# Attention operands stored as full-width hi/lo tiles, with row-split score matmuls that handle two heads (or two maps) per step, and slot tags re-budgeted

A Trainium2 kernel in Tile, reviewed for correctness before it was run.

## The reference

~~~python
import math
import jax, jax.numpy as jnp
from jax import lax
import numpy as np
D_MODEL = 1024
BATCH = 1
SEQ = 1024
DEPTH = 1
CHUNK = 64
BLOCK_Q = 128
SB_HEADS = 8
SB_HEAD_DIM = 64
SB_WIDTH = SB_HEADS * SB_HEAD_DIM
DIFF_HEADS = 4
DIFF_HEAD_DIM = 64
DIFF_WIDTH = DIFF_HEADS * 2 * DIFF_HEAD_DIM
REL_BUCKETS = 32
REL_MAX_DIST = 128
D_FF = 4 * D_MODEL
N_BRANCHES = 2
IN_COLS = 3 * SB_WIDTH + 3 * DIFF_WIDTH + N_BRANCHES * D_MODEL
NORM_EPS = 1e-6
kernel_name = "hybrid_stickbreak_diffattn_block"
def rms_norm(x, g):
    xf = x.astype(jnp.float32)
    y = xf * lax.rsqrt(jnp.mean(xf * xf, axis=-1, keepdims=True) + NORM_EPS)
    return (y * g.astype(jnp.float32)).astype(x.dtype)
def t5_bucket(rel):
    half = REL_BUCKETS // 2
    max_exact = half // 2
    ret = jnp.where(rel > 0, half, 0)
    n = jnp.abs(rel)
    nf = jnp.maximum(n, 1).astype(jnp.float32)
    large = max_exact + (jnp.log(nf / max_exact) / math.log(REL_MAX_DIST / max_exact)
                         * (half - max_exact)).astype(jnp.int32)
    large = jnp.minimum(large, half - 1)
    return ret + jnp.where(n < max_exact, n, large)
def to_blocks(t):
    b, s, h, d = t.shape
    return t.reshape(b, s // BLOCK_Q, BLOCK_Q, h, d).transpose(1, 0, 3, 2, 4)
def from_blocks(t):
    nb, b, h, q, d = t.shape
    return t.transpose(1, 0, 3, 2, 4).reshape(b, nb * q, h * d)
def stick_breaking_attention(q, k, v):
    seq = q.shape[1]
    scale = SB_HEAD_DIM ** -0.5
    kh = k.transpose(0, 2, 1, 3)
    vh = v.transpose(0, 2, 1, 3)
    k_pos = jnp.arange(seq, dtype=jnp.int32)
    q_pos = k_pos.reshape(seq // BLOCK_Q, BLOCK_Q)
    def block(args):
        qb, qp = args
        z = jnp.einsum('bhqd,bhkd->bhqk', qb, kh).astype(jnp.float32) * scale
        causal = k_pos[None, :] < qp[:, None]
        log_beta = jax.nn.log_sigmoid(z)
        log_one_minus = jnp.where(causal, jax.nn.log_sigmoid(-z), 0.0)
        shifted = jnp.concatenate([log_one_minus[..., 1:], jnp.zeros_like(log_one_minus[..., :1])], axis=-1)
        tail = lax.cumsum(shifted, axis=shifted.ndim - 1, reverse=True)
        w = jnp.where(causal, jnp.exp(log_beta + tail), 0.0)
        return jnp.einsum('bhqk,bhkd->bhqd', w.astype(vh.dtype), vh)
    out = lax.map(block, (to_blocks(q), q_pos))
    return from_blocks(out)
def differential_attention(q1, q2, k1, k2, v, lam, rel_bias):
    seq = q1.shape[1]
    scale = DIFF_HEAD_DIM ** -0.5
    k1h = k1.transpose(0, 2, 1, 3)
    k2h = k2.transpose(0, 2, 1, 3)
    vh = v.transpose(0, 2, 1, 3)
    k_pos = jnp.arange(seq, dtype=jnp.int32)
    q_pos = k_pos.reshape(seq // BLOCK_Q, BLOCK_Q)
    neg = jnp.finfo(jnp.float32).min
    table = rel_bias.astype(jnp.float32)
    def block(args):
        q1b, q2b, qp = args
        allowed = k_pos[None, :] < (qp[:, None] // CHUNK + 1) * CHUNK
        bias = jnp.transpose(table[t5_bucket(k_pos[None, :] - qp[:, None])], (2, 0, 1))
        def probs(qb, kh):
            s = jnp.einsum('bhqd,bhkd->bhqk', qb, kh).astype(jnp.float32) * scale + bias
            return jax.nn.softmax(jnp.where(allowed, s, neg), axis=-1)
        a = probs(q1b, k1h) - lam * probs(q2b, k2h)
        return jnp.einsum('bhqk,bhkd->bhqd', a.astype(vh.dtype), vh)
    out = lax.map(block, (to_blocks(q1), to_blocks(q2), q_pos))
    nb, b, h, q, d = out.shape
    return out.transpose(1, 0, 3, 2, 4).reshape(b, nb * q, h, d)
def setup_inputs(seed: int = 0) -> dict:
    key = jax.random.key(seed)
    ks = jax.random.split(key, 20)
    f32 = jnp.float32
    def w(k, shape, fan_in):
        return jax.random.normal(k, shape, f32) * (fan_in ** -0.5)
    def gain(k, shape):
        return 1.0 + 0.02 * jax.random.normal(k, shape, f32)
    return {
        "x": jax.random.normal(ks[0], (BATCH, SEQ, D_MODEL), f32),
        "w_in": w(ks[1], (DEPTH, D_MODEL, IN_COLS), D_MODEL),
        "w_sb_out": w(ks[2], (DEPTH, SB_WIDTH, D_MODEL), SB_WIDTH),
        "w_diff_out": w(ks[3], (DEPTH, DIFF_WIDTH, D_MODEL), DIFF_WIDTH),
        "w_o": w(ks[4], (DEPTH, D_MODEL, D_MODEL), D_MODEL),
        "lambda_q1": 0.1 * jax.random.normal(ks[5], (DEPTH, DIFF_HEAD_DIM), f32),
        "lambda_k1": 0.1 * jax.random.normal(ks[6], (DEPTH, DIFF_HEAD_DIM), f32),
        "lambda_q2": 0.1 * jax.random.normal(ks[7], (DEPTH, DIFF_HEAD_DIM), f32),
        "lambda_k2": 0.1 * jax.random.normal(ks[8], (DEPTH, DIFF_HEAD_DIM), f32),
        "w_subln": gain(ks[9], (DEPTH, 2 * DIFF_HEAD_DIM)),
        "rel_bias": 0.5 * jax.random.normal(ks[10], (REL_BUCKETS, DIFF_HEADS), f32),
        "g_pre_mix": gain(ks[11], (DEPTH, D_MODEL)),
        "g_post_mix": gain(ks[12], (DEPTH, D_MODEL)),
        "g_pre_mlp": gain(ks[13], (DEPTH, D_MODEL)),
        "g_post_mlp": gain(ks[14], (DEPTH, D_MODEL)),
        "w_up": w(ks[15], (DEPTH, D_MODEL, D_FF), D_MODEL),
        "w_down": w(ks[16], (DEPTH, D_FF, D_MODEL), D_FF),
    }
def reference(x, w_in, w_sb_out, w_diff_out, w_o, lambda_q1, lambda_k1, lambda_q2, lambda_k2,
              w_subln, rel_bias, g_pre_mix, g_post_mix, g_pre_mlp, g_post_mlp, w_up, w_down):
    b, s, _ = x.shape
    for l in range(DEPTH):
        h = rms_norm(x, g_pre_mix[l])
        proj = h @ w_in[l]
        c0 = 3 * SB_WIDTH
        c1 = c0 + 3 * DIFF_WIDTH
        sb_q, sb_k, sb_v = jnp.split(proj[..., :c0], 3, axis=-1)
        d_q, d_k, d_v = jnp.split(proj[..., c0:c1], 3, axis=-1)
        gates = jax.nn.sigmoid(proj[..., c1:].astype(jnp.float32)).astype(x.dtype)
        gate_sb, gate_diff = jnp.split(gates, N_BRANCHES, axis=-1)
        sb_shape = (b, s, SB_HEADS, SB_HEAD_DIM)
        y_sb = stick_breaking_attention(sb_q.reshape(sb_shape), sb_k.reshape(sb_shape), sb_v.reshape(sb_shape))
        d_q = d_q.reshape(b, s, DIFF_HEADS, 2, DIFF_HEAD_DIM)
        d_k = d_k.reshape(b, s, DIFF_HEADS, 2, DIFF_HEAD_DIM)
        d_v = d_v.reshape(b, s, DIFF_HEADS, 2 * DIFF_HEAD_DIM)
        lam_init = 0.8 - 0.6 * math.exp(-0.3 * l)
        lam = (jnp.exp(jnp.sum(lambda_q1[l].astype(jnp.float32) * lambda_k1[l].astype(jnp.float32)))
               - jnp.exp(jnp.sum(lambda_q2[l].astype(jnp.float32) * lambda_k2[l].astype(jnp.float32)))
               + lam_init)
        y_diff = differential_attention(d_q[..., 0, :], d_q[..., 1, :], d_k[..., 0, :], d_k[..., 1, :],
                                        d_v, lam, rel_bias)
        y_diff = (rms_norm(y_diff, w_subln[l]) * (1.0 - lam_init)).reshape(b, s, DIFF_WIDTH)
        merged = gate_sb * (y_sb @ w_sb_out[l]) + gate_diff * (y_diff @ w_diff_out[l])
        x = x + rms_norm(merged @ w_o[l], g_post_mix[l])
        h = rms_norm(x, g_pre_mlp[l])
        u = jnp.square(jax.nn.relu(h @ w_up[l]))
        x = x + rms_norm(u @ w_down[l], g_post_mlp[l])
    return x
_drawn_inputs = setup_inputs
def setup_inputs(seed=0):
    import zlib
    import numpy as np
    out = dict(_drawn_inputs(seed))
    spreads = {}
    factors = {'lambda_q1': 64.0,
     'w_subln': 4.401,
     'g_post_mix': 10.551,
     'g_pre_mlp': 12.679,
     'g_post_mlp': 18.233}
    for name, (base, spread) in spreads.items():
        noise = np.random.default_rng([zlib.crc32(name.encode()), seed]).standard_normal(out[name].shape)
        drawn = base * np.exp(spread * noise) if base else spread * noise
        out[name] = __import__('jax').numpy.asarray(drawn.astype(out[name].dtype))
    for name, factor in factors.items():
        out[name] = (out[name] * factor).astype(out[name].dtype)
    return out
~~~

## The kernel before

This version passed the check below.

Parts that the change does not touch are left out, as marked.

~~~python
from contextlib import ExitStack
from functools import partial
import concourse.bass as bass
import concourse.tile as tile
from concourse import mybir
from concourse.masks import make_identity
from concourse._compat import with_exitstack
F32 = mybir.dt.float32
F32R = mybir.dt.float32r
AF = mybir.ActivationFunctionType
ALU = mybir.AluOpType
PSUM = bass.MemoryType.PSUM
DRAM = bass.MemoryType.DRAM
P = 128
S = 1024
D = 1024
NK = D // P
NT = S // P
HALF = 512
N_SB = 4
N_DIFF = 4
DH = 64
SCALE = DH ** -0.5
EPS = 1e-6
ROOT = D ** -0.5
LAM_INIT = 0.2
BIG = 3.0e38
NREL = 1152
DFF = 4096
NF = DFF // P
ORDER = (3, 1, 2, 0)
GATES = [range(0, 2), range(2, 2), range(2, 4), range(4, 4), range(4, 6), range(6, 6), range(6, 8), range(8, 8)]
SBQ, SBK, DFQ, DFK, GATE = 0, 4, 12, 16, 24
@with_exitstack
def hybrid_block_kernel(
# ... lines 36 to 38 left out
    w_in: bass.AP,
    w_v: bass.AP,
    w_mix: bass.AP,
    w_o: bass.AP,
# ... lines 43 to 51 left out
):
    nc = tc.nc
    cpool = ctx.enter_context(tc.tile_pool(name="cpool", bufs=1))
    stream = ctx.enter_context(tc.tile_pool(name="stream", bufs=2))
    big = ctx.enter_context(tc.tile_pool(name="big", bufs=16))
    dram = ctx.enter_context(tc.tile_pool(name="dram", bufs=1, space=DRAM))
    ps = ctx.enter_context(tc.tile_pool(name="ps", bufs=1, space=PSUM))
    def acc_tile(name):
        return ps.tile([P, HALF], F32, tag="acc", name=name, bufs=2)
    def tr_tile(name):
        return ps.tile([P, HALF], F32, tag="tr", name=name, bufs=2)
    turn = [0]
    def any_tile(name, tags=("acc", "sc", "av")):
        turn[0] += 1
        return ps.tile([P, HALF], F32, tag=tags[turn[0] % len(tags)], name=name, bufs=2)
    def f32(ap):
        return ap.bitcast(F32)
    def big_tile(name, dt=F32R):
        return big.tile([P, S], dt, tag="big", name=name)
    def big_pair(name):
        return big.tile([P, 2, HALF], F32R, tag="big", name=name)
    def tmp_tile(name):
        return stream.tile([P, HALF], F32, tag="tmp", name=name, bufs=1)
    def load_split(src, name, hi=None, lo=None):
        raw = stream.tile([P, S], F32, tag="raw", name=f"raw_{name}")
        nc.sync.dma_start(out=raw, in_=src)
        if hi is None:
            hi = stream.tile([P, S], F32R, tag="w", name=f"hi_{name}", bufs=4)
            lo = stream.tile([P, S], F32R, tag="w", name=f"lo_{name}", bufs=4)
        nc.scalar.copy(hi, raw)
        nc.vector.tensor_tensor(lo, raw, f32(hi), op=ALU.subtract)
        return hi, lo
    def mean_square(x, junk, accum):
        nc.scalar.activation(junk, x, AF.Square, scale=ROOT, accum_out=accum)
    def rstd_of(ms, pool, name):
        r = pool.tile([P, 1], F32, tag="rstd", name=f"rstd_{name}", bufs=4)
        if len(ms) == 1:
            nc.gpsimd.tensor_scalar(r, ms[0], EPS, 0.0, op0=ALU.add, op1=ALU.add)
        else:
            nc.gpsimd.tensor_scalar(r, ms[0], ms[1], EPS, op0=ALU.add, op1=ALU.add)
        nc.gpsimd.tensor_tensor(r, r, neg_half, op=ALU.pow)
        return r
    ident = cpool.tile([P, P], F32, name="ident")
    make_identity(nc, ident)
    neg_half = cpool.tile([P, 1], F32, name="neg_half")
    nc.gpsimd.memset(neg_half, -0.5)
    ones = cpool.tile([P, P], F32R, name="ones")
    nc.gpsimd.memset(f32(ones), 1.0)
    y_dram = [dram.tile([P, 2, S], F32, name=f"y_dram{u}") for u in range(N_SB + N_DIFF)]
    gate_dram = dram.tile([2 * NK, P, S], F32, name="gate_dram")
    x2_dram = dram.tile([S, D], F32, name="x2_dram")
    h_dram = [[dram.tile([P, 4, HALF], F32, name=f"h_dram{j}{c}") for c in range(2)] for j in range(2)]
    s_dram = {
        name: [dram.tile([P, 2, HALF], F32, name=f"s_dram{name}{i}") for i in range(NF // 4)]
        for name in ("A11", "A12", "A22", "S1", "S2", "S3", "S4")
    }
    bias_dram = dram.tile([N_DIFF, NREL], F32, name="bias_dram")
    bias_rows = dram.tile([N_DIFF, P, NREL], F32, name="bias_rows")
    g_pre_mix = cpool.tile([P, NK], F32, name="g_pre_mix")
    subln = cpool.tile([P, 1], F32, name="subln")
    def load_constants():
        nc.sync.dma_start(out=g_pre_mix, in_=g_cols)
        nc.sync.dma_start(out=subln, in_=w_subln)
        nc.vector.tensor_scalar_mul(subln, subln, 1.0 - LAM_INIT)
    with ExitStack() as actx:
        pa = actx.enter_context(tc.tile_pool(name="pa", bufs=2))
        h_hi = [big_tile(f"h_hi{k}") for k in range(NK)]
        h_lo = [big_tile(f"h_lo{k}") for k in range(NK)]
        def normalised(c):
            xs = []
            for t in range(4 * c, 4 * c + 4):
                if t == 6:
                    last = pa.tile([P, 2, D], F32, tag="v", name="x_67", bufs=3)
                if t < 6:
                    xt = pa.tile([P, D], F32, tag="big_s" if t < 4 else "kh", name=f"x_{t}", bufs=4)
                else:
                    xt = last[:, t - 6, :]
                nc.sync.dma_start(out=xt, in_=x[t * P:(t + 1) * P, :])
                junk = pa.tile([P, D], F32, tag="bias", name=f"junk_{t}", bufs=1)
                ssq = pa.tile([P, 1], F32, tag="ssq", name=f"ssq_{t}", bufs=4)
                mean_square(xt, junk, ssq)
                r = rstd_of([ssq], pa, f"x{t}")
                nc.vector.tensor_scalar_mul(xt, xt, r)
                xs.append(xt)
            return xs
        def transpose_h(c, xs):
            for k in range(NK):
                tr = any_tile(f"trx_{c}_{k}", ("tr", "sc", "av"))
                for j in range(4):
                    nc.tensor.transpose(tr[:, j * P:(j + 1) * P], xs[j][:, k * P:(k + 1) * P], ident)
                cs = slice(c * HALF, (c + 1) * HALF)
                g = g_pre_mix[:, k:k + 1]
                nc.scalar.activation(h_hi[k][:, cs], tr, AF.Copy, scale=g)
                nc.vector.scalar_tensor_tensor(
                    h_lo[k][:, cs], tr, g, f32(h_hi[k][:, cs]), op0=ALU.mult, op1=ALU.subtract
                )
        early = {}
        def project(blk, name, done):
            w_hi, w_lo = early.pop(name, None) or load_split(w_in[blk], name)
            for c in range(2):
                acc = acc_tile(f"acc_{name}_{c}")
                cs = slice(c * HALF, (c + 1) * HALF)
                for k in range(NK):
                    ks = slice(k * P, (k + 1) * P)
                    nc.tensor.matmul(acc, w_hi[:, ks], h_hi[k][:, cs], start=(k == 0), stop=False)
                    nc.tensor.matmul(acc, w_hi[:, ks], h_lo[k][:, cs], start=False, stop=False)
                    nc.tensor.matmul(acc, w_lo[:, ks], h_hi[k][:, cs], start=False, stop=(k == NK - 1))
                done(c, cs, acc)
                yield
        LO, HI = slice(0, DH), slice(DH, P)
        def project_q(blk, name, scale, qs):
            qs += [pa.tile([P, S], F32R, tag="qs", name=f"qs_{name}_{a}", bufs=4) for a in range(2)]
            def done(c, cs, acc):
                for a, (own, other) in enumerate(((LO, HI), (HI, LO))):
                    nc.scalar.activation(qs[a][own, cs], acc[own], AF.Copy, scale=scale)
                    nc.vector.scalar_tensor_tensor(
                        qs[a][other, cs], acc[own], scale, f32(qs[a][own, cs]),
                        op0=ALU.mult, op1=ALU.subtract,
                    )
            yield from project(blk, name, done)
        def project_k(blk, name, kh, kl):
            kh += [pa.tile([P, S], F32R, tag="kh", name=f"kh_{name}_{a}", bufs=4) for a in range(2)]
            kl += [pa.tile([P, S], F32R, tag="kl", name=f"kl_{name}_{a}", bufs=4) for a in range(2)]
            def done(c, cs, acc):
                for a, own in enumerate((LO, HI)):
                    nc.scalar.copy(kh[a][own, cs], acc[own])
                    nc.vector.tensor_tensor(kl[a][own, cs], acc[own], f32(kh[a][own, cs]), op=ALU.subtract)
            yield from project(blk, name, done)
            for a, (own, other) in enumerate(((LO, HI), (HI, LO))):
                nc.sync.dma_start(out=f32(kh[a][other]), in_=f32(kh[a][own]))
                nc.sync.dma_start(out=f32(kl[a][other]), in_=f32(kl[a][own]))
        def project_v(grp, name, diff, vs):
            parts = early.pop(name, None) or [load_split(w_v[2 * grp + i], f"{name}_{i}") for i in range(2)]
            vs += [pa.tile([P, NT, 2 * P], F32R, tag="v", name=f"v_{name}_{u}", bufs=3) for u in range(2)]
            for t in range(NT):
                acc = any_tile(f"acc_{name}_{t}") if name == "sbv0" else acc_tile(f"acc_{name}_{t}")
                ts = slice(t * P, (t + 1) * P)
                for k in range(NK):
                    w_hi, w_lo = parts[k // 4]
                    ks = slice((k % 4) * 256, (k % 4 + 1) * 256)
                    nc.tensor.matmul(acc[:, :256], h_hi[k][:, ts], w_hi[:, ks], start=(k == 0), stop=False)
                    nc.tensor.matmul(acc[:, :256], h_hi[k][:, ts], w_lo[:, ks], start=False, stop=False)
                    nc.tensor.matmul(acc[:, :256], h_lo[k][:, ts], w_hi[:, ks], start=False, stop=(k == NK - 1))
                for u in range(2):
                    src = acc[:, u * P:(u + 1) * P]
                    if diff:
                        hi, lo = vs[u][:, t, 0:P], vs[u][:, t, P:2 * P]
                    else:
                        v4 = vs[u][:, t, :].rearrange("p (a l d) -> p a l d", a=2, l=2)
                        hi, lo = v4[:, :, 0, :], v4[:, :, 1, :]
                        src = src.rearrange("p (a d) -> p a d", a=2)
                    nc.scalar.copy(hi, src)
                    nc.vector.tensor_tensor(lo, src, f32(hi), op=ALU.subtract)
                if t % 2:
                    yield
        def scores(qs, kh, kl, qt, c0, c1, name):
            z = ps.tile([P, HALF], F32, tag="sc", name=name, bufs=2)
            q = qs[:, qt * P:(qt + 1) * P]
            nc.tensor.matmul(z[:, :c1 - c0], q, kh[:, c0:c1], start=True, stop=False)
            nc.tensor.matmul(z[:, :c1 - c0], q, kl[:, c0:c1], start=False, stop=True)
            return z[:, :c1 - c0]
        def score_tile(qt, name):
            if qt < 4:
                return pa.tile([P, HALF], F32, tag="small_s", name=name, bufs=4)
            return pa.tile([P, S], F32, tag="big_s", name=name, bufs=4)
        def chunks(n):
            return [(c, min(c + HALF, n)) for c in range(0, n, HALF)]
        def transposed(w, j, name):
            for g in range(j + 1):
                tr = tr_tile(f"tr_{name}_{g}")
                cols = [(2 * g, 0), (2 * g, 1)]
                cols += [(2 * g + 1, 0), (2 * g + 1, 1)] if g < j else [(2 * g + 1, 1)]
                for i, (kb, qi) in enumerate(cols):
                    nc.tensor.transpose(
                        tr[:, i * P:(i + 1) * P], w[qi][:, kb * P:(kb + 1) * P], ident
                    )
                n = len(cols) * P
                hi = pa.tile([P, HALF], F32R, tag="wt_hi", name=f"wth_{name}_{g}", bufs=2)
                lo = pa.tile([P, HALF], F32R, tag="wt_lo", name=f"wtl_{name}_{g}", bufs=2)
                nc.scalar.copy(hi[:, :n], tr[:, :n])
                nc.vector.tensor_tensor(lo[:, :n], tr[:, :n], f32(hi[:, :n]), op=ALU.subtract)
                yield 2 * g, slice(0, 256), hi[:, 0:256], lo[:, 0:256]
                if g < j:
                    yield 2 * g + 1, slice(0, 256), hi[:, 256:512], lo[:, 256:512]
                else:
                    yield 2 * g + 1, slice(P, 256), hi[:, 256:384], lo[:, 256:384]
        def finish_sb(u, a, j, w, v):
            av = ps.tile([P, HALF], F32, tag="av", name=f"av_{u}_{a}_{j}", bufs=2)
            for kb, qc, hi, lo in transposed(w, j, f"sb{u}_{a}_{j}"):
                st = v[:, kb, a * P:(a + 1) * P]
                nc.tensor.matmul(av[:, qc], st, hi, start=(kb == 0), stop=False)
                nc.tensor.matmul(av[:, qc], st, lo, start=False, stop=(kb == 2 * j + 1))
            part = pa.tile([P, 256], F32, tag="part", name=f"part_{u}_{a}_{j}", bufs=4)[LO]
            nc.scalar.copy(part, av[HI, 0:256])
            nc.vector.tensor_tensor(part, av[LO, 0:256], part, op=ALU.add)
            yt = pa.tile([P, 2, 256], F32R, tag="yt", name=f"yt_{u}_{a}_{j}")
            nc.scalar.copy(yt[LO, 0, :], part)
            nc.vector.tensor_tensor(yt[LO, 1, :], part, f32(yt[LO, 0, :]), op=ALU.subtract)
            nc.sync.dma_start(
                out=y_dram[u][a * DH:(a + 1) * DH, :, j * 256:(j + 1) * 256], in_=f32(yt[LO])
            )
        def steps_sb(u, qs, kh, kl, v):
            for a in range(2):
                for j in ORDER:
                    w = []
                    for qt in (2 * j, 2 * j + 1):
                        nk = (qt + 1) * P
                        name = f"{u}_{a}_{qt}"
                        beta, rest = score_tile(qt, f"beta_{name}"), score_tile(qt, f"rest_{name}")
                        for c0, c1 in chunks(nk):
                            z = scores(qs[a], kh[a], kl[a], qt, c0, c1, f"z_{name}_{c0}")
                            nc.scalar.activation(rest[:, c0:c1], z, AF.Sigmoid, scale=-1.0)
                            last_sigmoid[0] = nc.scalar.activation(beta[:, c0:c1], z, AF.Sigmoid)
                        dg = slice(nk - P, nk)
                        for tl, fill in ((rest, 1.0), (beta, 0.0)):
                            nc.gpsimd.affine_select(
                                tl[:, dg], tl[:, dg], pattern=[[-1, P]], compare_op=ALU.is_gt,
                                fill=fill, base=0, channel_multiplier=1,
                            )
                        back = rest[:, nk - 1::-1]
                        nc.vector.tensor_tensor_scan(back, back, back, 1.0, op0=ALU.mult, op1=ALU.bypass)
                        nc.vector.tensor_tensor(
                            beta[:, :nk - 1], beta[:, :nk - 1], rest[:, 1:nk], op=ALU.mult
                        )
                        w.append(beta)
                    yield 4 * j + 3, partial(finish_sb, u, a, j, w, v)
        def finish_diff(h, j, w, v):
            av = ps.tile([P, HALF], F32, tag="av", name=f"avd_{h}_{j}", bufs=2)[:, 0:256]
            for kb, qc, hi, lo in transposed(w, j, f"df{h}_{j}"):
                nc.tensor.matmul(av[:, qc], v[:, kb, 0:P], hi, start=(kb == 0), stop=False)
                nc.tensor.matmul(av[:, qc], v[:, kb, 0:P], lo, start=False, stop=False)
                nc.tensor.matmul(av[:, qc], v[:, kb, P:2 * P], hi, start=False, stop=(kb == 2 * j + 1))
            yt, sq, r, w = (
                pa.tile([P, 256], F32, tag="part", name=f"{n}_{h}_{j}", bufs=4) for n in ("y", "sq", "r", "w")
            )
            nc.scalar.copy(yt, av)
            nc.scalar.activation(sq, yt, AF.Square)
            both = pa.tile([P, 2, 256], F32R, tag="yt", name=f"sqp_{h}_{j}")
            nc.scalar.copy(both[:, 0, :], sq)
            nc.vector.tensor_tensor(both[:, 1, :], sq, f32(both[:, 0, :]), op=ALU.subtract)
            ss = ps.tile([P, HALF], F32, tag="av", name=f"ss_{h}_{j}", bufs=2)[:, 0:256]
            nc.tensor.matmul(ss, ones, both[:, 0, :], start=True, stop=False)
            nc.tensor.matmul(ss, ones, both[:, 1, :], start=False, stop=True)
            nc.vector.tensor_scalar(sq, ss, 1.0 / P, EPS, op0=ALU.mult, op1=ALU.add)
            nc.scalar.activation(r, sq, AF.Ln)
            nc.scalar.activation(r, r, AF.Exp, scale=-0.5)
            nc.vector.tensor_mul(sq, sq, r)
            nc.vector.scalar_tensor_tensor(w, sq, -0.5, r, op0=ALU.mult, op1=ALU.mult)
            nc.vector.scalar_tensor_tensor(w, w, 1.5, r, op0=ALU.add, op1=ALU.mult)
            nc.vector.scalar_tensor_tensor(yt, yt, subln, w, op0=ALU.mult, op1=ALU.mult)
            both = pa.tile([P, 2, 256], F32R, tag="yt", name=f"yp_{h}_{j}")
            nc.scalar.copy(both[:, 0, :], yt)
            nc.vector.tensor_tensor(both[:, 1, :], yt, f32(both[:, 0, :]), op=ALU.subtract)
            nc.sync.dma_start(out=y_dram[N_SB + h][:, :, j * 256:(j + 1) * 256], in_=f32(both))
        def steps_diff(h, qs, kh, kl, v):
            bias = pa.tile([P, S], F32, tag="bias", name=f"bias_{h}", bufs=1)
            nc.sync.dma_start(
                out=bias, in_=bass.AP(bias_rows.tensor, h * P * NREL + P - 1, [[NREL - 1, P], [1, S]])
            )
            nc.gpsimd.memset(bias[0:DH, S - DH:S], BIG)
            for j in ORDER:
                w = []
                for qt in (2 * j, 2 * j + 1):
                    nk = (qt + 1) * P
                    probs = []
                    sums = pa.tile([P, 2], F32, tag="sums", name=f"sums_{h}_{qt}", bufs=4)
                    for m in range(2):
                        name = f"{h}_{m}_{qt}"
                        s = score_tile(qt, f"s_{name}")
                        low = None
                        for c0, c1 in chunks(nk):
                            z = scores(qs[m], kh[m], kl[m], qt, c0, c1, f"z_{name}_{c0}")
                            prev, low = low, pa.tile([P, 1], F32, tag="low", name=f"low_{name}_{c0}", bufs=6)
                            nc.vector.tensor_tensor_reduce(
                                out=s[:, c0:c1], in0=z, in1=bias[:, S - nk + c0:S - nk + c1],
                                scale=1.0, scalar=BIG if prev is None else prev,
                                op0=ALU.add, op1=ALU.min, accum_out=low,
                            )
                        e = nc.scalar.activation(
                            s[:, :nk], s[:, :nk], AF.Exp, bias=low, scale=-1.0,
                            accum_out=sums[:, m:m + 1],
                        )
                        after_sigmoids(e)
                        probs.append(s)
                    nc.vector.reciprocal(sums, sums)
                    nc.vector.tensor_mul(sums[:, 1:2], sums[:, 1:2], lam)
                    p1, p2 = probs
                    nc.vector.tensor_scalar_mul(p2[:, :nk], p2[:, :nk], sums[:, 1:2])
                    nc.vector.scalar_tensor_tensor(
                        p1[:, :nk], p1[:, :nk], sums[:, 0:1], p2[:, :nk], op0=ALU.mult, op1=ALU.subtract
                    )
                    w.append(p1)
                yield 4 * j + 3, partial(finish_diff, h, j, w, v)
        last_sigmoid = [None]
        def after(ins, first):
            tc.add_manual_dep(
# ... lines 348 to 354 left out
        def setup_bias():
            tbl = pa.tile([32, N_DIFF], F32, tag="tbl", name="tbl", bufs=1)
            nc.sync.dma_start(out=tbl, in_=rel_bias)
            for c in range(3):
                cs = slice(c * 384, (c + 1) * 384)
                oh = pa.tile([32, 384], F32, tag="wt_hi" if c < 2 else "wt_lo", name=f"oh_{c}")
                nc.sync.dma_start(out=oh, in_=onehot[:, cs])
                bp = acc_tile(f"bp_{c}")
                nc.tensor.matmul(bp[:N_DIFF, :384], tbl, oh, start=True, stop=True)
                bvec = pa.tile([N_DIFF, 384], F32, tag="yt", name=f"bvec_{c}")
                nc.vector.tensor_scalar_mul(bvec, bp[:N_DIFF, :384], -1.0)
                nc.sync.dma_start(out=bias_dram[:, cs], in_=bvec)
            for h in range(N_DIFF):
                nc.sync.dma_start(out=bias_rows[h], in_=bias_dram[h:h + 1, :].broadcast_to([P, NREL]))
        def setup_lam():
            l4 = pa.tile([P, 4, DH], F32, tag="big_s", name="l4", bufs=4)
            nc.sync.dma_start(out=l4, in_=lam4.broadcast_to([P, 4, DH]))
            dots = cpool.tile([P, 2], F32, name="dots")
            prod = pa.tile([P, 2, DH], F32, tag="small_s", name="prod", bufs=4)
            nc.vector.tensor_mul(prod, l4[:, 0:2], l4[:, 2:4])
            nc.vector.reduce_sum(dots, prod, axis=mybir.AxisListType.X)
            after_sigmoids(nc.scalar.activation(dots, dots, AF.Exp))
            lam = cpool.tile([P, 1], F32, name="lam")
            nc.vector.tensor_tensor(lam, dots[:, 0:1], dots[:, 1:2], op=ALU.subtract)
            nc.vector.tensor_scalar_add(lam, lam, LAM_INIT)
            return lam
        def gate(b):
            def done(c, cs, acc):
                gt = tmp_tile(f"gt_{b}_{c}")
                nc.any.tensor_copy(gt, acc)
                nc.sync.dma_start(out=gate_dram[b, :, cs], in_=gt)
            yield from project(GATE + b, f"gate{b}", done)
        vs, operands = {}, {}
        def prepare(u):
            h = u % N_SB
            qblk, kblk, scale, name, diff = (
                (SBQ, SBK, SCALE, "sb", False) if u < N_SB else (DFQ, DFK, -SCALE, "df", True)
            )
            qs, kh, kl = [], [], []
            yield from project_q(qblk + h, f"{name}q{h}", scale, qs)
            yield from project_k(kblk + h, f"{name}k{h}", kh, kl)
            if u % 2 == 0:
                pair = []
                yield from project_v(u // 2, f"{name}v{h}", diff, pair)
                vs[u], vs[u + 1] = pair
            operands[u] = (qs, kh, kl, vs[u])
        n_units = N_SB + N_DIFF
        def fill(u, gates):
            if u + 1 < n_units:
                yield from prepare(u + 1)
            for b in gates:
                yield from gate(b)
        xs = normalised(0)
        load_constants()
        early["sbq0"] = load_split(w_in[SBQ], "sbq0")
        transpose_h(0, xs)
        early["sbk0"] = load_split(w_in[SBK], "sbk0")
        qs, kh, kl, pair = [], [], [], []
        parts = [project_q(SBQ, "sbq0", SCALE, qs), project_k(SBK, "sbk0", kh, kl), project_v(0, "sbv0", False, pair)]
        early["sbv0"] = [
            load_split(
                w_v[i], f"sbv0_{i}", *(pa.tile([P, S], F32R, tag=n, name=f"{n}_sbv0_{i}", bufs=4) for n in ("qs", "kl"))
            ) for i in range(2)
        ]
        xs = normalised(1)
        next(parts[0])
        for i in (1, 2, 2):
            next(parts[i])
        transpose_h(1, xs)
        for part in parts:
            for _ in part:
                pass
        operands[0] = (qs, kh, kl, pair[0])
        vs[1] = pair[1]
        setup_bias()
        waiting = None
        for u in range(n_units):
            if u == N_SB:
                tables.append(nc.scalar.preload_act_table_set("natural_log_exp_and_others"))
                after(tables[0], last_sigmoid[0])
                lam = setup_lam()
            filler, done, cost = fill(u, GATES[u]), 0, 0
            size = 2 * len(GATES[u]) + (0 if u + 1 == n_units else 4 if u % 2 == 0 else 8)
            total = 36 * (2 if u < N_SB else 1)
            for weight, finish in (steps_sb(u, *operands[u]) if u < N_SB else steps_diff(u - N_SB, *operands[u])):
                if waiting is not None:
                    waiting()
                waiting = finish
                cost += weight
                while done * total < cost * size:
                    next(filler, None)
                    done += 1
            for _ in filler:
                pass
        waiting()
        for b in range(GATES[-1].stop, 2 * NK):
            for _ in gate(b):
                pass
        def load_gate(b, i):
            g = pa.tile([P, S], F32, tag="big_s", name=f"g_{b}_{i}", bufs=4)
            nc.sync.dma_start(out=g, in_=gate_dram[i * NK + b])
            nc.scalar.activation(g, g, AF.Sigmoid)
            return g
        y = []
        for u in range(N_SB + N_DIFF):
            if u < 6:
                tag = ("qs", "kh", "kl")[u % 3]
                parts = [pa.tile([P, S], F32R, tag=tag, name=f"y{u}_{p}", bufs=4) for p in range(2)]
            else:
                both = pa.tile([P, 2, S], F32R, tag="v", name=f"y{u}", bufs=3)
                parts = [both[:, p, :] for p in range(2)]
            for p in range(2):
                nc.sync.dma_start(out=f32(parts[p]), in_=y_dram[u][:, p, :])
            y.append(parts)
        m_hi = [[None] * (NK // 2), [None] * (NK // 2)]
        m_lo = [[None] * (NK // 2), [None] * (NK // 2)]
        for b in range(NK):
            w_hi, w_lo = load_split(w_mix[b], f"mix{b}")
            g = [load_gate(b, i) for i in range(2)]
            accs = [[any_tile(f"mix{b}_{i}_{c}") for c in range(2)] for i in range(2)]
            for k in range(NK):
                i, ks = k // 4, slice(k * P, (k + 1) * P)
                y_hi, y_lo = y[k]
                for st, mv, first, last in ((w_hi, y_hi, True, False), (w_hi, y_lo, False, False), (w_lo, y_hi, False, True)):
                    for c in range(2):
                        cs = slice(c * HALF, (c + 1) * HALF)
                        nc.tensor.matmul(
                            accs[i][c], st[:, ks], mv[:, cs],
                            start=(first and k % 4 == 0), stop=(last and k % 4 == 3),
                        )
            for c in range(2):
                cs = slice(c * HALF, (c + 1) * HALF)
                if b % 2 == 0:
                    m_hi[c][b // 2] = big_pair(f"m_hi{c}_{b}")
                    m_lo[c][b // 2] = big_pair(f"m_lo{c}_{b}")
                hi, lo = m_hi[c][b // 2][:, b % 2, :], m_lo[c][b // 2][:, b % 2, :]
                for i in range(2):
                    nc.vector.tensor_mul(g[i][:, cs], accs[i][c], g[i][:, cs])
                m = g[0][:, cs]
                nc.vector.tensor_add(m, m, g[1][:, cs])
                nc.scalar.copy(hi, m)
                nc.vector.tensor_tensor(lo, m, f32(hi), op=ALU.subtract)
    pb = ctx.enter_context(tc.tile_pool(name="pb", bufs=2))
    def page(name, shape=None, dt=F32R):
        return pb.tile(shape or [P, S], dt, tag="page", name=name, bufs=24)
    def pair_page(name, dt=F32R):
        return page(name, [P, 2, HALF], dt)
    def wide(name, dt=F32):
        return stream.tile([P, 2, HALF], dt, tag="w", name=name, bufs=4)
    def tmp_tile(name):
        return pb.tile([P, HALF], F32, tag="tmp", name=name, bufs=2)
    def row(name, shape=None):
        return pb.tile(shape or [P, S], F32, tag="row", name=name, bufs=4)
    def raw_tile(name, shape=None):
        return stream.tile(shape or [P, S], F32, tag="raw", name=f"raw_{name}")
    def split(hi, lo, raw):
        nc.scalar.copy(hi, raw)
        nc.vector.tensor_tensor(lo, raw, f32(hi), op=ALU.subtract)
    def bank(tag, name):
        return ps.tile([P, HALF], F32, tag=tag, name=name, bufs=2)
    BANKS = ("acc", "sc", "av", "tr")
    wo = []
    for k in range(NK):
        parts = (page(f"wo_hi{k}"), page(f"wo_lo{k}")) if k > 1 else ()
        wo.append(load_split(w_o[k * P:(k + 1) * P, :], f"wo{k}", *parts))
    def load_row(i, tile_):
        nc.sync.dma_start(out=tile_, in_=g_rows[i:i + 1, :].broadcast_to([P, D]))
        return tile_
    g_post, g_pre = (load_row(i, page(f"grow{i}", [P, D], F32)) for i in range(2))
# ... lines 524 to 530 left out
    def finish_tile(t):
        c, tt = t // 4, t % 4
        ts = slice(tt * P, (tt + 1) * P)
        accs = [any_tile(f"o_{t}_{n}") for n in range(2)]
        for k in range(NK):
            hi, lo = wo[k]
            mh, ml = m_hi[c][k // 2][:, k % 2, ts], m_lo[c][k // 2][:, k % 2, ts]
            for st, mv, first, last in ((mh, hi, True, False), (mh, lo, False, False), (ml, hi, False, True)):
                for n in range(2):
                    nc.tensor.matmul(
                        accs[n], st, mv[:, n * HALF:(n + 1) * HALF],
                        start=(first and k == 0), stop=(last and k == NK - 1),
                    )
        xt, o = row(f"xr_{t}"), row(f"or_{t}")
        nc.sync.dma_start(out=xt, in_=x[t * P:(t + 1) * P, :])
        s2 = pb.tile([P, 2], F32, tag="ssq", name=f"s2_{t}", bufs=4)
        for n in range(2):
            mean_square(accs[n], o[:, n * HALF:(n + 1) * HALF], s2[:, n:n + 1])
        r = rstd_of([s2[:, 0:1], s2[:, 1:2]], pb, f"o{t}")
        for n in range(2):
            ns = slice(n * HALF, (n + 1) * HALF)
            nc.vector.tensor_mul(o[:, ns], accs[n], g_post[:, ns])
        nc.vector.scalar_tensor_tensor(xt, o, r, xt, op0=ALU.mult, op1=ALU.add)
        ssq = pb.tile([P, 1], F32, tag="ssq1", name=f"sx_{t}", bufs=4)
        mean_square(xt, o, ssq)
        nc.scalar.dma_start(out=x2_dram[t * P:(t + 1) * P, :], in_=xt)
        r = rstd_of([ssq], pb, f"x2{t}")
        nc.vector.scalar_tensor_tensor(o, xt, r, g_pre, op0=ALU.mult, op1=ALU.mult)
        return partial(store_h, t, c, ts, o)
    def store_h(t, c, ts, o):
        for j in range(2):
            tr = tr_tile(f"trh_{t}_{j}")
            for i in range(4):
                k = 4 * j + i
                nc.tensor.transpose(tr[:, i * P:(i + 1) * P], o[:, k * P:(k + 1) * P], ident)
            if t >= NT - 2:
                for q in range(2):
                    nc.scalar.copy(hraw[j, 1, q][:, :, ts], tr[:, q * 256:(q + 1) * 256].rearrange("p (k t) -> p k t", k=2))
                continue
            ht = tmp_tile(f"ht_{t}_{j}")
            nc.scalar.copy(ht, tr)
            nc.scalar.dma_start(out=h_dram[j][c][:, :, ts], in_=ht.rearrange("p (k t) -> p k t", k=4))
    UP = NF // 2
    AHEAD = 4
    def raw_up(f, name):
        raw = raw_tile(name)
        nc.sync.dma_start(out=raw, in_=w_up[f])
        return raw
    def split_f0(n, raw):
        hi, lo = page(f"wa_hi{n}"), page(f"wa_lo{n}")
        split(hi, lo, raw)
        return hi, lo
    EARLY, LATE = slice(0, HALF - P), slice(HALF - P, HALF)
    FROM_DRAM = slice(0, HALF - 2 * P)
    hraw = {}
    def load_h():
        for q in range(2):
            for j, c in ((0, 1), (0, 0), (1, 1), (1, 0)):
                make = wide if q == 0 else pair_f32 if c else row_pair
                hraw[j, c, q] = make(f"hraw{j}{c}{q}")
                cs = FROM_DRAM if c else slice(0, HALF)
# ... lines 592 to 594 left out
    def row_pair(name):
        return row(name, [P, 2, HALF])
    def sums(n, s1=None):
        if n % 2:
            f0, f1 = (row(f"up{n}_{i}") for i in range(2))
# ... lines 600 to 621 left out
    for t in range(NT):
# ... lines 623 to 641 left out
        if t == 4:
            summed = sums(0, stream.tile([P, HALF], F32, tag="tmp", name="s1_0", bufs=1))
    def product(acc, a, b, first=True):
        a_hi, a_lo = a
        for k in range(4):
# ... lines 647 to 692 left out
    STORED = ("A11", "S1", "S2", "A22", "S3", "S4", "A12")
# ... lines 694 to 751 left out
    def tmp1(name):
        return stream.tile([P, HALF], F32, tag="tmp", name=name, bufs=1)
    PP = UP // 2
    BY_TILE = 4
# ... lines 756 to 771 left out
    def big_f32(name):
        return big.tile([P, 2, HALF], F32, tag="big", name=name)
# ... lines 774 to 811 left out
    def begin_rows(t, tot):
        xt, o = big_f32(f"xf_{t}"), big_f32(f"of_{t}")
        nc.sync.dma_start(out=xt.rearrange("p a b -> p (a b)"), in_=x2_dram[t * P:(t + 1) * P, :])
        s2 = pb.tile([P, 2], F32, tag="ssq", name=f"sf2_{t}", bufs=4)
# ... lines 816 to 897 left out
def kernel(**inputs):
# ... lines 899 to 903 left out
    for name, a in _layout(inputs).items():
        a = np.ascontiguousarray(a)
        arrays[f"in_{name}_dram"] = a
        args.append(
            nc.dram_tensor(f"in_{name}_dram", a.shape, mybir.dt.from_np(a.dtype), kind="ExternalInput").ap()
        )
    args.append(nc.dram_tensor("out_dram", (S, D), F32, kind="ExternalOutput").ap())
# ... lines 911 to 915 left out
~~~

## The change

Each 128-row query or key block holds two heads (or the two maps of a differential head), one in partitions 0-63 and one in 64-127. The new code keeps one hi tile and one lo tile per block. It computes both score maps together with three K=64 matmuls each, placed in separate row groups and separate PSUM banks so that they can overlap on the PE array. This removes the stacked copies of q and k and the DMAs that duplicated the key halves. The stick-breaking loop now advances both heads per query tile, and the freed SBUF goes to six score slots per size.

~~~diff
--- before.py
+++ after.py
@@ -122,9 +122,9 @@
             for t in range(4 * c, 4 * c + 4):
                 if t == 6:
                     last = pa.tile([P, 2, D], F32, tag="v", name="x_67", bufs=3)
                 if t < 6:
-                    xt = pa.tile([P, D], F32, tag="big_s" if t < 4 else "kh", name=f"x_{t}", bufs=4)
+                    xt = pa.tile([P, D], F32, tag="big_s" if t < 4 else "k", name=f"x_{t}", bufs=6 if t < 4 else 4)
                 else:
                     xt = last[:, t - 6, :]
                 nc.sync.dma_start(out=xt, in_=x[t * P:(t + 1) * P, :])
                 junk = pa.tile([P, D], F32, tag="bias", name=f"junk_{t}", bufs=1)
@@ -158,29 +158,17 @@
                     nc.tensor.matmul(acc, w_lo[:, ks], h_hi[k][:, cs], start=False, stop=(k == NK - 1))
                 done(c, cs, acc)
                 yield
         LO, HI = slice(0, DH), slice(DH, P)
-        def project_q(blk, name, scale, qs):
-            qs += [pa.tile([P, S], F32R, tag="qs", name=f"qs_{name}_{a}", bufs=4) for a in range(2)]
+        def project_split(blk, name, tag, scale, parts):
+            parts += [pa.tile([P, S], F32R, tag=tag, name=f"{tag}_{name}_{p}", bufs=4) for p in range(2)]
+            hi, lo = parts
             def done(c, cs, acc):
-                for a, (own, other) in enumerate(((LO, HI), (HI, LO))):
-                    nc.scalar.activation(qs[a][own, cs], acc[own], AF.Copy, scale=scale)
-                    nc.vector.scalar_tensor_tensor(
-                        qs[a][other, cs], acc[own], scale, f32(qs[a][own, cs]),
-                        op0=ALU.mult, op1=ALU.subtract,
-                    )
+                nc.scalar.activation(hi[:, cs], acc, AF.Copy, scale=scale)
+                nc.vector.scalar_tensor_tensor(
+                    lo[:, cs], acc, scale, f32(hi[:, cs]), op0=ALU.mult, op1=ALU.subtract,
+                )
             yield from project(blk, name, done)
-        def project_k(blk, name, kh, kl):
-            kh += [pa.tile([P, S], F32R, tag="kh", name=f"kh_{name}_{a}", bufs=4) for a in range(2)]
-            kl += [pa.tile([P, S], F32R, tag="kl", name=f"kl_{name}_{a}", bufs=4) for a in range(2)]
-            def done(c, cs, acc):
-                for a, own in enumerate((LO, HI)):
-                    nc.scalar.copy(kh[a][own, cs], acc[own])
-                    nc.vector.tensor_tensor(kl[a][own, cs], acc[own], f32(kh[a][own, cs]), op=ALU.subtract)
-            yield from project(blk, name, done)
-            for a, (own, other) in enumerate(((LO, HI), (HI, LO))):
-                nc.sync.dma_start(out=f32(kh[a][other]), in_=f32(kh[a][own]))
-                nc.sync.dma_start(out=f32(kl[a][other]), in_=f32(kl[a][own]))
         def project_v(grp, name, diff, vs):
             parts = early.pop(name, None) or [load_split(w_v[2 * grp + i], f"{name}_{i}") for i in range(2)]
             vs += [pa.tile([P, NT, 2 * P], F32R, tag="v", name=f"v_{name}_{u}", bufs=3) for u in range(2)]
             for t in range(NT):
@@ -203,18 +191,20 @@
                     nc.scalar.copy(hi, src)
                     nc.vector.tensor_tensor(lo, src, f32(hi), op=ALU.subtract)
                 if t % 2:
                     yield
-        def scores(qs, kh, kl, qt, c0, c1, name):
-            z = ps.tile([P, HALF], F32, tag="sc", name=name, bufs=2)
-            q = qs[:, qt * P:(qt + 1) * P]
-            nc.tensor.matmul(z[:, :c1 - c0], q, kh[:, c0:c1], start=True, stop=False)
-            nc.tensor.matmul(z[:, :c1 - c0], q, kl[:, c0:c1], start=False, stop=True)
-            return z[:, :c1 - c0]
+        def scores(q, k, qt, c0, c1, name):
+            zs = [ps.tile([P, HALF], F32, tag="sc", name=f"{name}_{a}", bufs=2)[:, :c1 - c0] for a in range(2)]
+            for i, (qp, kp) in enumerate(((0, 0), (1, 0), (0, 1))):
+                for z, own in zip(zs, (LO, HI)):
+                    nc.tensor.matmul(
+                        z, q[qp][own, qt * P:(qt + 1) * P], k[kp][own, c0:c1], start=(i == 0), stop=(i == 2)
+                    )
+            return zs
         def score_tile(qt, name):
             if qt < 4:
-                return pa.tile([P, HALF], F32, tag="small_s", name=name, bufs=4)
-            return pa.tile([P, S], F32, tag="big_s", name=name, bufs=4)
+                return pa.tile([P, HALF], F32, tag="small_s", name=name, bufs=6)
+            return pa.tile([P, S], F32, tag="big_s", name=name, bufs=6)
         def chunks(n):
             return [(c, min(c + HALF, n)) for c in range(0, n, HALF)]
         def transposed(w, j, name):
             for g in range(j + 1):
@@ -249,21 +239,20 @@
             nc.vector.tensor_tensor(yt[LO, 1, :], part, f32(yt[LO, 0, :]), op=ALU.subtract)
             nc.sync.dma_start(
                 out=y_dram[u][a * DH:(a + 1) * DH, :, j * 256:(j + 1) * 256], in_=f32(yt[LO])
             )
-        def steps_sb(u, qs, kh, kl, v):
-            for a in range(2):
-                for j in ORDER:
-                    w = []
-                    for qt in (2 * j, 2 * j + 1):
-                        nk = (qt + 1) * P
-                        name = f"{u}_{a}_{qt}"
-                        beta, rest = score_tile(qt, f"beta_{name}"), score_tile(qt, f"rest_{name}")
-                        for c0, c1 in chunks(nk):
-                            z = scores(qs[a], kh[a], kl[a], qt, c0, c1, f"z_{name}_{c0}")
+        def steps_sb(u, q, k, v):
+            for j in ORDER:
+                w = [[], []]
+                for qt in (2 * j, 2 * j + 1):
+                    nk = (qt + 1) * P
+                    tiles = [[score_tile(qt, f"{n}_{u}_{a}_{qt}") for n in ("beta", "rest")] for a in range(2)]
+                    for c0, c1 in chunks(nk):
+                        for (beta, rest), z in zip(tiles, scores(q, k, qt, c0, c1, f"z_{u}_{qt}_{c0}")):
                             nc.scalar.activation(rest[:, c0:c1], z, AF.Sigmoid, scale=-1.0)
                             last_sigmoid[0] = nc.scalar.activation(beta[:, c0:c1], z, AF.Sigmoid)
-                        dg = slice(nk - P, nk)
+                    dg = slice(nk - P, nk)
+                    for a, (beta, rest) in enumerate(tiles):
                         for tl, fill in ((rest, 1.0), (beta, 0.0)):
                             nc.gpsimd.affine_select(
                                 tl[:, dg], tl[:, dg], pattern=[[-1, P]], compare_op=ALU.is_gt,
                                 fill=fill, base=0, channel_multiplier=1,
@@ -272,10 +261,10 @@
                         nc.vector.tensor_tensor_scan(back, back, back, 1.0, op0=ALU.mult, op1=ALU.bypass)
                         nc.vector.tensor_tensor(
                             beta[:, :nk - 1], beta[:, :nk - 1], rest[:, 1:nk], op=ALU.mult
                         )
-                        w.append(beta)
-                    yield 4 * j + 3, partial(finish_sb, u, a, j, w, v)
+                        w[a].append(beta)
+                    yield 2 * qt + 2, [partial(finish_sb, u, a, j, w[a], v) for a in range(2)] if qt % 2 else []
         def finish_diff(h, j, w, v):
             av = ps.tile([P, HALF], F32, tag="av", name=f"avd_{h}_{j}", bufs=2)[:, 0:256]
             for kb, qc, hi, lo in transposed(w, j, f"df{h}_{j}"):
                 nc.tensor.matmul(av[:, qc], v[:, kb, 0:P], hi, start=(kb == 0), stop=False)
@@ -302,9 +291,9 @@
             both = pa.tile([P, 2, 256], F32R, tag="yt", name=f"yp_{h}_{j}")
             nc.scalar.copy(both[:, 0, :], yt)
             nc.vector.tensor_tensor(both[:, 1, :], yt, f32(both[:, 0, :]), op=ALU.subtract)
             nc.sync.dma_start(out=y_dram[N_SB + h][:, :, j * 256:(j + 1) * 256], in_=f32(both))
-        def steps_diff(h, qs, kh, kl, v):
+        def steps_diff(h, q, k, v):
             bias = pa.tile([P, S], F32, tag="bias", name=f"bias_{h}", bufs=1)
             nc.sync.dma_start(
                 out=bias, in_=bass.AP(bias_rows.tensor, h * P * NREL + P - 1, [[NREL - 1, P], [1, S]])
             )
@@ -312,37 +301,35 @@
             for j in ORDER:
                 w = []
                 for qt in (2 * j, 2 * j + 1):
                     nk = (qt + 1) * P
-                    probs = []
                     sums = pa.tile([P, 2], F32, tag="sums", name=f"sums_{h}_{qt}", bufs=4)
-                    for m in range(2):
-                        name = f"{h}_{m}_{qt}"
-                        s = score_tile(qt, f"s_{name}")
-                        low = None
-                        for c0, c1 in chunks(nk):
-                            z = scores(qs[m], kh[m], kl[m], qt, c0, c1, f"z_{name}_{c0}")
-                            prev, low = low, pa.tile([P, 1], F32, tag="low", name=f"low_{name}_{c0}", bufs=6)
+                    probs = [score_tile(qt, f"s_{h}_{m}_{qt}") for m in range(2)]
+                    low = [None, None]
+                    for c0, c1 in chunks(nk):
+                        for m, z in enumerate(scores(q, k, qt, c0, c1, f"zd_{h}_{qt}_{c0}")):
+                            prev = low[m]
+                            low[m] = pa.tile([P, 1], F32, tag="low", name=f"low_{h}_{m}_{qt}_{c0}", bufs=8)
                             nc.vector.tensor_tensor_reduce(
-                                out=s[:, c0:c1], in0=z, in1=bias[:, S - nk + c0:S - nk + c1],
+                                out=probs[m][:, c0:c1], in0=z, in1=bias[:, S - nk + c0:S - nk + c1],
                                 scale=1.0, scalar=BIG if prev is None else prev,
-                                op0=ALU.add, op1=ALU.min, accum_out=low,
+                                op0=ALU.add, op1=ALU.min, accum_out=low[m],
                             )
+                    for m, s in enumerate(probs):
                         e = nc.scalar.activation(
-                            s[:, :nk], s[:, :nk], AF.Exp, bias=low, scale=-1.0,
+                            s[:, :nk], s[:, :nk], AF.Exp, bias=low[m], scale=-1.0,
                             accum_out=sums[:, m:m + 1],
                         )
                         after_sigmoids(e)
-                        probs.append(s)
                     nc.vector.reciprocal(sums, sums)
                     nc.vector.tensor_mul(sums[:, 1:2], sums[:, 1:2], lam)
                     p1, p2 = probs
                     nc.vector.tensor_scalar_mul(p2[:, :nk], p2[:, :nk], sums[:, 1:2])
                     nc.vector.scalar_tensor_tensor(
                         p1[:, :nk], p1[:, :nk], sums[:, 0:1], p2[:, :nk], op0=ALU.mult, op1=ALU.subtract
                     )
                     w.append(p1)
-                yield 4 * j + 3, partial(finish_diff, h, j, w, v)
+                yield 4 * j + 3, [partial(finish_diff, h, j, w, v)]
         last_sigmoid = [None]
         def after(ins, first):
             tc.add_manual_dep(
                 ins.ins, first.ins.name,
@@ -366,12 +353,12 @@
                 nc.sync.dma_start(out=bias_dram[:, cs], in_=bvec)
             for h in range(N_DIFF):
                 nc.sync.dma_start(out=bias_rows[h], in_=bias_dram[h:h + 1, :].broadcast_to([P, NREL]))
         def setup_lam():
-            l4 = pa.tile([P, 4, DH], F32, tag="big_s", name="l4", bufs=4)
+            l4 = pa.tile([P, 4, DH], F32, tag="big_s", name="l4", bufs=6)
             nc.sync.dma_start(out=l4, in_=lam4.broadcast_to([P, 4, DH]))
             dots = cpool.tile([P, 2], F32, name="dots")
-            prod = pa.tile([P, 2, DH], F32, tag="small_s", name="prod", bufs=4)
+            prod = pa.tile([P, 2, DH], F32, tag="small_s", name="prod", bufs=6)
             nc.vector.tensor_mul(prod, l4[:, 0:2], l4[:, 2:4])
             nc.vector.reduce_sum(dots, prod, axis=mybir.AxisListType.X)
             after_sigmoids(nc.scalar.activation(dots, dots, AF.Exp))
             lam = cpool.tile([P, 1], F32, name="lam")
@@ -389,16 +376,16 @@
             h = u % N_SB
             qblk, kblk, scale, name, diff = (
                 (SBQ, SBK, SCALE, "sb", False) if u < N_SB else (DFQ, DFK, -SCALE, "df", True)
             )
-            qs, kh, kl = [], [], []
-            yield from project_q(qblk + h, f"{name}q{h}", scale, qs)
-            yield from project_k(kblk + h, f"{name}k{h}", kh, kl)
+            q, k = [], []
+            yield from project_split(qblk + h, f"{name}q{h}", "q", scale, q)
+            yield from project_split(kblk + h, f"{name}k{h}", "k", 1.0, k)
             if u % 2 == 0:
                 pair = []
                 yield from project_v(u // 2, f"{name}v{h}", diff, pair)
                 vs[u], vs[u + 1] = pair
-            operands[u] = (qs, kh, kl, vs[u])
+            operands[u] = (q, k, vs[u])
         n_units = N_SB + N_DIFF
         def fill(u, gates):
             if u + 1 < n_units:
                 yield from prepare(u + 1)
@@ -408,13 +395,13 @@
         load_constants()
         early["sbq0"] = load_split(w_in[SBQ], "sbq0")
         transpose_h(0, xs)
         early["sbk0"] = load_split(w_in[SBK], "sbk0")
-        qs, kh, kl, pair = [], [], [], []
-        parts = [project_q(SBQ, "sbq0", SCALE, qs), project_k(SBK, "sbk0", kh, kl), project_v(0, "sbv0", False, pair)]
+        q, k, pair = [], [], []
+        parts = [project_split(SBQ, "sbq0", "q", SCALE, q), project_split(SBK, "sbk0", "k", 1.0, k), project_v(0, "sbv0", False, pair)]
         early["sbv0"] = [
             load_split(
-                w_v[i], f"sbv0_{i}", *(pa.tile([P, S], F32R, tag=n, name=f"{n}_sbv0_{i}", bufs=4) for n in ("qs", "kl"))
+                w_v[i], f"sbv0_{i}", *(pa.tile([P, S], F32R, tag=n, name=f"{n}_sbv0_{i}", bufs=b) for n, b in (("q", 4), ("big_s", 6)))
             ) for i in range(2)
         ]
         xs = normalised(1)
         next(parts[0])
@@ -423,12 +410,12 @@
         transpose_h(1, xs)
         for part in parts:
             for _ in part:
                 pass
-        operands[0] = (qs, kh, kl, pair[0])
+        operands[0] = (q, k, pair[0])
         vs[1] = pair[1]
         setup_bias()
-        waiting = None
+        waiting = []
         for u in range(n_units):
             if u == N_SB:
                 tables.append(nc.scalar.preload_act_table_set("natural_log_exp_and_others"))
                 after(tables[0], last_sigmoid[0])
@@ -436,31 +423,32 @@
             filler, done, cost = fill(u, GATES[u]), 0, 0
             size = 2 * len(GATES[u]) + (0 if u + 1 == n_units else 4 if u % 2 == 0 else 8)
             total = 36 * (2 if u < N_SB else 1)
             for weight, finish in (steps_sb(u, *operands[u]) if u < N_SB else steps_diff(u - N_SB, *operands[u])):
-                if waiting is not None:
-                    waiting()
+                for f in waiting:
+                    f()
                 waiting = finish
                 cost += weight
                 while done * total < cost * size:
                     next(filler, None)
                     done += 1
             for _ in filler:
                 pass
-        waiting()
+        for f in waiting:
+            f()
         for b in range(GATES[-1].stop, 2 * NK):
             for _ in gate(b):
                 pass
         def load_gate(b, i):
-            g = pa.tile([P, S], F32, tag="big_s", name=f"g_{b}_{i}", bufs=4)
+            g = pa.tile([P, S], F32, tag="big_s", name=f"g_{b}_{i}", bufs=6)
             nc.sync.dma_start(out=g, in_=gate_dram[i * NK + b])
             nc.scalar.activation(g, g, AF.Sigmoid)
             return g
         y = []
         for u in range(N_SB + N_DIFF):
-            if u < 6:
-                tag = ("qs", "kh", "kl")[u % 3]
-                parts = [pa.tile([P, S], F32R, tag=tag, name=f"y{u}_{p}", bufs=4) for p in range(2)]
+            if u < 5:
+                tag, bufs = (("q", 4), ("k", 4), ("big_s", 6))[u // 2]
+                parts = [pa.tile([P, S], F32R, tag=tag, name=f"y{u}_{p}", bufs=bufs) for p in range(2)]
             else:
                 both = pa.tile([P, 2, S], F32R, tag="v", name=f"y{u}", bufs=3)
                 parts = [both[:, p, :] for p in range(2)]
             for p in range(2):
~~~

## The check

The check is the build for the chip, then a run in the instruction-level simulator with its race detector on. The run must end, and the outputs must be finite and agree with the reference within bounds. The ways it can end:

A. it passes
B. a data race: two accesses to the same memory (SBUF, PSUM or DRAM) that nothing orders, a PSUM bank conflict among them
C. a semaphore race: a wait that different increments can meet, or an increment or clear that is not ordered with a wait and can change what the wait sees
D. deadlock or hang: instructions wait on each other for ever, whether the build finds the cycle, the simulator stops, or the run times out
E. NaN or inf turns up in an output or on the way
F. wrong values: finite, but they differ from the reference by more than the check allows
G. a read of memory that was never written or still holds another tile's data, or an access out of bounds
H. the build refuses the kernel: no space, an operand or instruction that the hardware rules do not allow, or a check of the builder such as low-precision accumulation
I. the chip stops the program with an error

## The review, before the run

**Score slots (`big_s`, `small_s`, 6 each), the tightest count.** In `steps_sb`, qt=6 takes four `big_s` tiles: beta and rest for both heads. Both rests are finished after the `beta * rest` product. At qt=7 the two old betas stay held for `finish_sb` and four new tiles arrive, which makes 2 + 4 = 6, exactly the budget.

This relies on slots coming from a free pool and not from a fixed ring, and that is how Tile allocates. The finishers run one yield late, but `ORDER = (3, 1, 2, 0)` alternates sizes. The j=3 betas are consumed after qt=2, before qt=4 asks for `big_s`. The j=1 betas are consumed after qt=4, before qt=0 asks for `small_s`. Across units, the j=0 betas are consumed after the next unit's qt=6, or after its qt=7 if that unit is differential. `prod` in `setup_lam` finds 4 of 6 `small_s` slots held. Program order is feasible for every tag, so in-order slot assignment cannot lock.

**Startup reuse.**
- `big_s` holds x_0..x_3 plus two `sbv0` lo tiles, 6 in total, all dead before `steps_sb(0)`.
- `q` holds two `sbv0` hi tiles plus two for `sbq0`, 4 in total. `prepare(1)` follows the exhausted `project_v`.
- `k` holds x_4, x_5 and two for `sbk0`, 4 in total.
- In steady state, units u and u+1 need 2 + 2 in both `q` and `k`.

**Tail reuse.** `y` takes four `q`, four `k`, two `big_s` and three `v` slots. `load_gate` then uses two of the four remaining `big_s` slots per block. `v` has three slots, and every value tile is dead after the last `waiting` loop. `[P, 2, S]` and `[P, NT, 256]` are both 8 KiB.

**SBUF space.** The changed tags went from 72 KiB to 68 KiB per partition. `low` grows by two tiny tiles. `bufs` agrees at every visible use of each tag.

**PSUM.** `scores` fills both `sc` banks. Each head accumulates only in its own bank, with `start=(i == 0)` and `stop=(i == 2)`. The interleaved groups are therefore in different zero regions, and neither start clears the other's written bits. The PSUM page of the Trainium skill warns about different row tiles writing one bank at once. Here LO goes only to z0 and HI only to z1, and a bank changes hands only after its ACT or DVE readers release it. The eight-bank total is unchanged.

**Operand layout.** `q[qp][own, ...]` and `k[kp][own, ...]` both start at partition 0 or both at 64, with K=64 and M=128, a legal row tile. The HI matmuls start at partition 64 in float32r, a form not seen in the shown parts of the old code. This place deserves the least trust. The skill's tensor-engine page allows start 64, and the output still uses all 128 columns.

**Race check.** `hi` is written by ACT, and `lo` by DVE reading `hi` and `acc`. All are Tile tiles with tracked dependencies. The removed duplicating DMAs have no remaining reader. All operands of the split now start at partition 0.

**Uninitialised reads.** Both column chunks are written by `done` before the operands are published. Unit 0 drains every part first, and later units drain `filler`. Rest and beta are written to `nk` before any read.

**Numerics.** The products kept are hi·hi, lo·hi and hi·lo. Only lo·lo is dropped, the same three-term form the projections use. The scale is applied once, on q: SCALE for stick-breaking, -SCALE for differential. k uses 1.0.

**Bookkeeping.** Stick-breaking weights `2 * qt + 2` sum to 72 = 36·2, and differential weights sum to 36. `yield 2 * qt + 2, [...] if qt % 2 else []` parses as a pair with a conditional list. Each j makes fresh `w` lists. `low` keeps one chain per map, with at most four live per query tile against 8 slots.

**Table switch.** `last_sigmoid` is still the last sigmoid emitted. The two-bank `sc` rotation and first-write order keep earlier sigmoids ahead of it.

**Names.** The outer `k` list is not overwritten before `operands[0]`, and no visible `qs`, `kh` or `kl` reference outlives its definition.

Chances: A 88%, B 2%, C 1%, D 3%, E 0.5%, F 2%, G 1%, H 2%, I 0.5%.
Forecast: A

## The result

The version passed the check. It also gave the right result on a Trainium2 chip.

## Why

**Score slots.** The new `steps_sb` runs both heads per query tile, so `score_tile` needs more slots. At qt=6 four `big_s` tiles are first written: rest and beta for each head. Each rest is last read by `beta[:, :nk - 1], beta[:, :nk - 1], rest[:, 1:nk], op=ALU.mult`, so two betas remain. At qt=7 four more arrive, and 2 + 4 = 6, which is what `bufs=6` gives. The same count holds for qt=4 and 5, and for `small_s` at qt=2, 3 and at 0, 1.

`ORDER = (3, 1, 2, 0)` alternates large and small tiles. With that order, and a yield after every qt, the earlier finishers run before the same size is asked for again within the stick-breaking units: j=3's after qt=2, j=1's after qt=4, j=2's after qt=0, j=0's after the next stick-breaking unit's qt=6.

With `bufs=4`, code order would have run out of slots (not run). The waiter is head 1's first `rest` activation at qt=7, with two qt=6 betas and head 0's two new tiles holding all four slots. The qt=6 betas are released only in `finish_sb`, later in the code, and each head's `finish_sb` needs that head's qt=7 beta. Whether the scheduler could have escaped by moving head 0's remaining work and finisher ahead is not shown.

**The two score groups.** `scores` opens two accumulation groups and interleaves them. Each has its own `sc` tile, hence its own bank, and `start=(i == 0)`, `stop=(i == 2)` bound each group. The Trainium skill's PSUM page says that a start clears the written-bits of the whole bank on the quadrants written, and that two row tiles writing one bank at once collide. One shared bank split by columns would have run into both rules (not run): head 1's start would clear head 0's bits, so head 0's second product would overwrite its first.

**Partition pairing.** `q[qp][own, ...]` and `k[kp][own, ...]` use the same `own`, so both operands start at partition 0 or both at 64. The projections leave one head or map in each half, so no copy between halves is needed. That is why the removed duplicating DMAs have no reader left.

**Numerics.** The old stacked form gave all four products in two K=128 matmuls. The new triple `((0, 0), (1, 0), (0, 1))` keeps hi·hi, lo·hi and hi·lo and drops lo·lo. The projections already use three terms, and the outputs stayed within the bounds. The scale enters once, through `project_split`: SCALE or -SCALE on q, 1.0 on k. The hi and lo parts both use it, so lo is the remainder of the scaled value.

**Reused slots.** At the start `q` holds two `sbv0` hi tiles and two `sbq0` tiles; `k` holds x_4, x_5 and two `sbk0` tiles; `big_s` holds x_0 to x_3 and two `sbv0` lo tiles. The counts are 4, 4 and 6. At the end `y` takes four, four, two and three slots of `q`, `k`, `big_s` and `v`, which leaves four `big_s` slots for `load_gate`.

**Table switch.** `last_sigmoid[0]` ends as head 1's beta at qt=1 of the last stick-breaking unit. With nk=256 there is one chunk, so each of the four sigmoids there is the first write of a `small_s` tile, and first writes of one tag keep code order.

**Not settled.** No run isolates any of these places. Whether the two row groups overlapped in time, and what the change did to speed, is not shown. The lines of `after_sigmoids` are left out, so that part of the table ordering cannot be traced in full.

## On a chip

A simulator pass alone leaves open whether K=64 float32r matmuls in two row groups, writing two banks side by side, behave on silicon as modelled; the Trainium skill's PSUM page records that row tiles sharing a bank can give an error or silently wrong sums. Here the banks are separate by the code, and the run on a Trainium2 chip gave the right result. Overlap and speed rest on nothing shown.

## The review in hindsight

The forecast was right. The deciding step was the slot count: "2 + 4 = 6, exactly the budget", followed by when each finisher runs under `ORDER`. The note that this needs a free pool also holds: with a fixed ring of six, head 1's beta at qt=7 would fall on the slot still held by head 0's qt=6 beta.

The bank argument, "LO goes only to z0 and HI only to z1", closed the main PSUM risk by a line of code. The place named least trusted, float32r operands starting at partition 64, raised no trouble in either run.

One step was thinner than it should be. For the table switch the review relied partly on "The two-bank `sc` rotation", which orders successive score calls but not the two heads of the last call. First-write order in `small_s` is what does that, and the review named it only in passing.

## What to carry to other kernels

When a loop is changed to carry two heads at once, recount the live tiles of each tag at the worst step, including those held for a delayed consumer, and compare with `bufs`. When two accumulation groups that each begin with a start are interleaved on the same quadrants, check that each has its own PSUM bank, because a start clears written-bits across the whole bank on the quadrants it writes, and different row tiles of one tiling mode must not write one bank on the same quadrant at once. When a stacked operand layout is replaced, list the products that the old and the new form compute and check that any dropped term is one the tolerance can bear.
